# A change to a kernel

A Trainium2 kernel in raw Bass. Each change is traced through the code before it is run; then its result is given, and at the end why.

## The inputs

From the reference program:

~~~python
D_MODEL = 1024
BATCH = 1
SEQ = 256
DEPTH = 2
GRID_W = 64
CTX_LEN = 256
N_EVEN = (DEPTH + 1) // 2
N_ODD = DEPTH // 2
MLA_HEADS = 8
QK_NOPE_DIM = 64
QK_ROPE_DIM = 32
QK_HEAD_DIM = QK_NOPE_DIM + QK_ROPE_DIM
V_HEAD_DIM = 64
Q_LORA_RANK = 384
KV_LORA_RANK = 256
QK_SCALE = QK_HEAD_DIM ** -0.5
ROPE_BASE = 10000.0
BLOCK_Q = 128
CONV_GROUPS = 8
CONV_GROUP_DIM = 64
CONV_DIM = CONV_GROUPS * CONV_GROUP_DIM
CONV_WIDTH = 3
CONV_OFFSET = Q_LORA_RANK + KV_LORA_RANK + QK_ROPE_DIM
IN_PROJ_DIM = CONV_OFFSET + 3 * CONV_DIM
MIX_OUT_DIM = MLA_HEADS * V_HEAD_DIM + CONV_DIM
FOURIER_GROUPS = 4
FOURIER_GROUP_DIM = D_MODEL // FOURIER_GROUPS
D_FF = ((8 * D_MODEL + 3 * 256 - 1) // (3 * 256)) * 256
EPS = 1e-6
POOL_WINDOWS = (2, 4, 8, 16)
POOL_GROUP = 64
POOL_WIDTH = POOL_GROUP * len(POOL_WINDOWS)
ATTN_HEADS = 4
ATTN_HEAD_DIM = 64
ATTN_WIDTH = ATTN_HEADS * ATTN_HEAD_DIM
IDX_HEADS = 8
IDX_DIM = 64
TOPK_MAX = 256
Q_BLOCK = 128
HGRN_HEADS = 4
HGRN_EXPAND = 128
def setup_inputs(seed=0):
    out = dict(first_inputs(seed))
    for name, value in second_inputs(seed + 1).items():
        if name != "x":
            out[name + "_2"] = value
    return out
def setup_inputs(seed=0):
    import zlib
    import numpy as np
    out = dict(_drawn_inputs(seed))
    spreads = {}
    factors = {'ctx': 3.344,
     'norm2_g': 3.248,
     'q_norm_g': 8.0,
     'kv_norm_g': 8.0,
     'q_gain': 8.0,
     'k_gain': 8.0,
     'b_ada_2': 4.918,
     'pool_scale_2': 8.0,
     'hgrn_lb_2': 8.0,
     'hgrn_norm_g_2': 28.252,
     'rel_bias_2': 2.987}
    for name, (base, spread) in spreads.items():
        noise = np.random.default_rng([zlib.crc32(name.encode()), seed]).standard_normal(out[name].shape)
        drawn = base * np.exp(spread * noise) if base else spread * noise
        out[name] = __import__('jax').numpy.asarray(drawn.astype(out[name].dtype))
    for name, factor in factors.items():
        out[name] = (out[name] * factor).astype(out[name].dtype)
    return out
~~~

## The kernel

This version passes the check below. Parts that the changes do not touch are left out, as marked.

~~~python
from contextlib import ExitStack
import numpy as np
import concourse.bass as bass
from concourse import mybir
ALU = mybir.AluOpType
ACT = mybir.ActivationFunctionType
F32 = mybir.dt.float32
AX = mybir.AxisListType.X
P = 128
T = 256
D = 1024
KD = D // P
TT = T // P
FF = 2816
KF = FF // P
# ... lines 16 to 23 left out
AH, IH = 4, 8
TOPK = 64
BUCKETS, MAX_DIST = 32, 128
HH = 4
# ... lines 28 to 32 left out
SUBS = ["mla", "ffn", "fourier", "ffn", "ffn", "mix", "ffn", "ffn", "mix", "ffn"]
FIRST2 = 4
RAW = 4
MODC = 3 * D
ADA_N = MODC // P
FIRST_GATE = 2 * D // P
# ... lines 39 to 43 left out
ADA_IN_MLA = ADA_N - FIRST_GATE + ADA_N
ADA_IN_UNITS = [3, 2, 2, 3, 2, 0]
ADA_IN_CHUNKS = [[3] * 3 + [2] * 6, [2] * 9, [2] * 3 + [1] * 6, [3] * 2 + [2] * 7, [2] * 7 + [1] * 2, [0] * 9]
ADA_IN_RESULTS = [[2, 2, 2, 2, 2, 1, 2, 2]] * 5 + [[0] * 8]
ADA_IN_FOURIER = 9
ADA_IN_WF = [2, 2, 2, 1, 1, 1, 0, 0]
# ... lines 50 to 55 stand in the diff
SLOTS = 3
SLOT = 4096
NBANK = 3
HF, HQ, QI, KI, AQ, AK, HG = 0, 4, 8, 12, 13, 15, 17
NPROJ = 21
LEVELS = [64, 32, 16, 8, 4]
LEVEL_STEPS = 2 + len(LEVELS)
HEAD_ORDER = [0, 2, 1, 3]
VC, NVEC = {}, 0
for _name, _n in (("norm_g", 32), ("q_norm", 3), ("kv_norm", 2), ("q_gain", 2), ("conv", 12), ("ln_g", 48),
                  ("ln_b", 48), ("pool_scale", 4), ("lb", 8), ("hgrn_norm", 8)):
    VC[_name] = NVEC
    NVEC += _n
FIRST_PHASE = {"mla": "in_a", "ffn": "w13", "fourier": "dft", "mix": "qi"}
# ... lines 70 to 73 left out
def build(nc, I, out, stop=10, dbg=None):
    subs = SUBS[:stop]
    with ExitStack() as ctx:
        def sb(name, shape):
            return ctx.enter_context(nc.sbuf_tensor(name, shape, F32))
        def sem(name):
            return ctx.enter_context(nc.semaphore(name))
        ring = [sb(f"ring{i}", [P, SLOT]) for i in range(SLOTS)]
        ada_ring = [sb(f"ada_ring{i}", [P, D]) for i in range(ADA_SLOTS)]
        crow = sb("crow", [P, 2, D])
# ... lines 84 to 86 left out
        xc = sb("xc", [P, KD, T])
        sq = sb("sq", [P, KD, T])
# ... lines 89 to 94 left out
        yab = sb("yab", [P, 4, T])
        sil = sb("sil", [P, 2, T])
        sd = sb("sd", [P, T])
        rstd = sb("rstd", [P, T])
        bias = sb("bias", [P, AH, TT, T])
# ... lines 100 to 104 left out
        vec = sb("vec", [P, NVEC])
        small = sb("small", [P, 64])
        lbv = sb("lbv", [P, 8, HH])
        ones = sb("ones", [P, P])
        eps = sb("eps", [P, 2])
# ... lines 110 to 117 left out
        pstat = ctx.enter_context(nc.psum_tensor("pstat", [P, 512], F32))
        pa = [ctx.enter_context(nc.psum_tensor(f"small_ps{i}", [P, 512], F32)) for i in range(4)]
# ... lines 120 to 149 left out
        s_deviation = sem("deviation")
        s_dve_chain = sem("dve_chain")
# ... lines 152 to 188 left out
        s_mean_sums = sem("mean_sums")
# ... lines 190 to 212 left out
        s_tiles_added = sem("tiles_added")
        s_fold_ready = sem("fold_ready")
        s_fold_squares = sem("fold_squares")
# ... lines 216 to 241 left out
        s_mixer_tables_dma = sem("mixer_tables_dma")
        s_weights_ready = sem("weights_ready")
        s_weights_turned = sem("weights_turned")
        s_weights_turned_taken = sem("weights_turned_taken")
        s_x_centred = sem("x_centred")
        s_x_dma = sem("x_dma")
# ... lines 248 to 253 stand in the diff
            followed[key] = followed.get(key, 0) + times * (16 if s.num in by_dma else 1)
            return followed[key]
        by_dma = {x.num for x in (s_bias_dma, s_bias_rows_dma, s_cols_dma, s_ctx_dma, s_result_dma, s_tables_dma, s_bucket_tables_dma, s_x_dma,
                                      s_crow_dma, s_crow2_dma)}
        phases, takes, unit0, unit_end = [], [], {}, []
# ... lines 259 to 269 left out
        for s, kind in enumerate(subs):
# ... lines 271 to 279 left out
            elif kind == "fourier":
                phase(s, "dft", I["dft"], 1, 4 * FREQ + 6 * T, 12, "a")
                phase(s, "wf", I["w_f"], 2, 4096, 8, "d")
            elif kind == "ffn":
                phase(s, "w13", I["w13"][nf], KF // 2, 4096, KF, "d")
# ... lines 285 to 310 left out
        def taken(u):
            who, n = takes[u]
            return (s_taken_by_act if who == "a" else s_taken_by_dve), n
# ... lines 314 to 342 left out
        def tiles_scaled(s):
            return KD * (2 + sum(n and (folded(n) or n < FIRST2) for n in range(s + 1)))
# ... lines 345 to 407 left out
        def _(sp):
            for dst, src in ((sil[0:BUCKETS], I["onehot"]), (work[0:BUCKETS], I["relb"])):
                sp.dma_start(dst, src).then_inc(s_bucket_tables_dma, 16)
            sp.dma_start(cols[:], I["cols"]).then_inc(s_cols_dma, 16)
            sp.dma_start(crow[:, 0], I["crow"][:, 0]).then_inc(s_crow_dma, 16)
            sp.dma_start(ctx_row, I["crow_ctx"]).then_inc(s_crow_dma, 16)
            for n in range(FIRST_N):
                src = I["ada_pe"][BY_PE.index(n)] if n in BY_PE else I["ada_first"][n]
                sp.dma_start(first_weights(n), src).then_inc(s_ada_first_dma[n], 16)
                if n == 2:
                    for dst, src in ((vec[:], I["vec"]), (ada_b[:], I["ada_b"]), (ident[:], I["ident"]),
                                     (rope_rows, I["rope_rows"]), (gain_rows, I["gain_rows"])):
                        sp.dma_start(dst, src).then_inc(s_tables_dma, 16)
                if n == 3:
                    sp.dma_start(x[:], I["x"]).then_inc(s_x_dma, 16)
            def load(ph, i, j):
                n, slot = ph.first + j, (ph.first + j) % SLOTS
                if not isinstance(i, int):
                    sp.wait_ge(s_unit, i * SLOTS * ph.per + (ph.unit0 + (j + 1 - SLOTS) * ph.per))
                elif i * SLOTS + n >= SLOTS:
                    sp.wait_ge(s_unit, unit_end[i * SLOTS + n - SLOTS])
                sp.dma_start(ring[slot][:, 0:ph.cols], ph.src[i * SLOTS + j]).then_inc(s_weights[slot], 16)
            for ph in phases:
# ... lines 431 to 433 left out
                if ph.name == (0, "in_a"):
                    sp.dma_start(rec[:, 8:16], I["ctx"]).then_inc(s_ctx_dma, 16)
                    sp.dma_start(crow[:, 1], I["crow"][:, 1]).then_inc(s_crow2_dma, 16)
                if whole > 1:
                    with sp.Fori(1, whole) as i:
# ... lines 439 to 442 left out
                if ph.name == (0, "in_b"):
                    for dst, src in ((masks[:], I["masks"]), (causal[:], I["causal"]), (poolw[:], I["poolw"])):
                        sp.dma_start(dst, src).then_inc(s_mixer_tables_dma, 16)
                if ph.name == (0, "wo"):
                    sp.wait_ge(s_rope_tables_used, nth(sp, s_rope_tables_used))
                    sp.wait_ge(s_bias_rows_dma, nth(sp, s_bias_rows_dma, AH))
                    for a in range(AH):
                        for tt in range(TT):
                            at = 255 - P * tt
# ... lines 452 to 458 stand in the diff
        def _(pool):
            pool.memset(ones[:], 1.0).then_inc(s_fills, 1)
            pool.memset(eps[:, 0:1], 1e-6).then_inc(s_fills, 1)
            pool.memset(eps[:, 1:2], 1e-5).then_inc(s_fills, 1)
            pool.wait_ge(s_ada_first_dma[FIRST_N - 1], 16)
            ada_issued = [0]
            def ada_issue(used):
                while ada_issued[0] < min(used + ADA_SLOTS, ADA_N * len(subs) - FIRST_GATE):
# ... lines 467 to 471 left out
            def combine(ph, f, j):
                n, done = ph.first + RAW // 2 + j, f * CHUNKS + j
                if j:
                    pool.wait_ge(s_fourth_product, done - 1)
                    pool.wait_ge(s_sixth_product, done)
                else:
                    pool.wait_ge(s_unit, ph.unit0 + 2)
                    if folded(ph.name[0]):
                        pool.wait_ge(s_x_scaled, tiles_scaled(ph.name[0]))
# ... lines 481 to 483 left out
                W(combined_weights(j, 0), b12, b11, ALU.subtract).then_inc(s_weights_combined, 1)
                W(combined_weights(j, 2), b22, b12, ALU.subtract).then_inc(s_weights_combined, 1)
                ada_issue(ada_before(f) + ADA_IN_UNITS[f] + sum(ADA_IN_CHUNKS[f][:j]))
            def combine_result(s, f, b):
# ... lines 488 to 492 left out
                elif b == 1:
# ... lines 494 to 499 left out
                W(combined_result(b, 0, pairs), b12, b11, ALU.subtract).then_inc(s_weights_combined, 1)
                W(combined_result(b, 2, pairs), b22, b12, ALU.subtract).then_inc(s_weights_combined, 1)
                ada_issue(ada_before(f) + ADA_IN_UNITS[f] + sum(ADA_IN_CHUNKS[f]) + sum(ADA_IN_RESULTS[f][:b]))
            for s, kind in enumerate(subs):
# ... lines 504 to 512 left out
        def _(act):
# ... lines 514 to 528 left out
            def bias_rows_out():
                for a in range(AH):
                    act.wait_ge(s_bias_row_summed, nth(act, s_bias_row_summed))
                    rows = tok[:].rearrange("p a b -> p (a b)")[:, a * 512:(a + 1) * 512]
                    A(rows, pa[a][:], ACT.Copy).then_inc(s_bias_row_taken, 1)
# ... lines 534 to 539 left out
            def deviation(e=0):
                act.wait_ge(s_sums_over_features, nth(act, s_sums_over_features))
                A(sd[:], pstat[:, 0:T], ACT.Sqrt, scale=1.0 / D, bias=eps[:, e:e + 1]).then_inc(s_deviation, 1)
            def squares(dst, src, last_unit=None):
                for k in range(0, KD, 2):
                    if last_unit is not None:
                        act.wait_ge(*taken(last_unit - (KD - 1) + k + 1))
                    A(dst[:, k:k + 2], src[:, k:k + 2], ACT.Square).then_inc(s_squares, 1)
            def col(name, n=0):
                return vec[:, VC[name] + n:VC[name] + n + 1]
            def fold_in(s, before):
                centred = s > FIRST2
                if s < len(subs):
                    act.wait_ge(s_fold_ready, nth(act, s_fold_ready))
                if s < len(subs):
                    for k in range(KD):
                        act.wait_ge(*taken(before - (KD - 1) + k))
                        A(fold[:, k, 0:T], x[:, k], ACT.Copy, scale=fold_gain[:, k:k + 1]).then_inc(s_folded, 1)
                        if not centred and k % 2:
                            A(sq[:, k - 1:k + 1], x[:, k - 1:k + 1], ACT.Square).then_inc(s_fold_squares, 1)
                if centred:
                    for k in range(0, KD, 2):
                        act.wait_ge(s_x_centred, nth(act, s_x_centred))
                        A(sq[:, k:k + 2], xc[:, k:k + 2], ACT.Square).then_inc(s_fold_squares, 1)
                deviation(1 if centred else 0)
            def h_from_scaled():
                for k in range(KD):
                    act.wait_ge(s_x_scaled, nth(act, s_x_scaled))
                    A(h[:, k], xc[:, k], ACT.Identity, scale=fold_gain[:, k:k + 1],
                      bias=fold_shift[:, k:k + 1]).then_inc(s_h_ready, 1)
            def mla(s):
                u = unit0[s, "in_a"]
                def latent(u, parts, squared):
# ... lines 573 to 579 left out
                    A(squared, lin[u % NBANK][:, 0:n * T].rearrange("p (a b) -> p a b", a=n),
                      ACT.Square).then_inc(s_taken_by_act, 1)
# ... lines 582 to 584 left out
                def key_squares(j):
# ... lines 586 to 588 left out
                    A(k_square(j), pa[j][:].rearrange("p (h d) -> p h d", d=NOPE), ACT.Square).then_inc(s_key_squares, 1)
                def key_deviation(j):
                    act.wait_ge(s_key_sums, j + 1)
                    A(k_sd[:, 8 * j:8 * j + 8], k_sd[:, 8 * j:8 * j + 8], ACT.Sqrt, scale=1.0 / QKD,
                      bias=eps[:, 0:1]).then_inc(s_key_deviation, 1)
# ... lines 594 to 614 left out
                A(proj[:, 20, 0:P], lin[(u + 4) % NBANK][:, 0:P], ACT.Square).then_inc(s_taken_by_act, 1)
                for n in range(4):
# ... lines 617 to 621 left out
                    A(q_square(n), q, ACT.Square).then_inc(s_query_squares, 1)
# ... lines 623 to 629 left out
                A(q_sd, q_sd, ACT.Sqrt, scale=1.0 / QKD, bias=eps[:, 0:1]).then_inc(s_query_deviation, 1)
# ... lines 631 to 657 left out
                for n in range(2 * MLA_H + 1):
                    if n < 2 * MLA_H:
# ... lines 660 to 662 left out
                        A(p, lin[n % NBANK][:], ACT.Exp, scale=q_scale[:, 8 * tt + a:8 * tt + a + 1],
                          bias=small[:, 16 + n % 2:17 + n % 2],
# ... lines 665 to 676 left out
            def mix(s):
# ... lines 678 to 690 left out
                def exp_level(n):
                    act.wait_ge(s_exponents, nth(act, s_exponents))
                    A(xc[:, 4:8], xc[:, 0:4], ACT.Exp).then_inc(s_level_exps, 1)
                    if n == 6:
                        A(xc[:, 0:4], xc[:, 0:4], ACT.Exp, scale=-1.0).then_inc(s_level_exps, 1)
# ... lines 696 to 712 left out
                act.wait_ge(*taken(um + 3))
                A(rec[:, 0:4], proj[:, HF:HF + 4], ACT.Sigmoid, scale=-1.0).then_inc(s_sigmoid_z, 1)
                pair(um + 4, HQ)
                act.wait_ge(s_key_capped, nth(act, s_key_capped))
                A(proj[:, HF:HF + 4], proj[:, HF:HF + 4], ACT.Ln, scale=-1.0, bias=1.0).then_inc(s_log_forget, 1)
                pair(um + 5, HQ + 2)
                act.wait_ge(*taken(um + 5))
# ... lines 720 to 726 left out
                A(sq[:, 4:6], pa[0][:].rearrange("p (a b) -> p a b", a=2), ACT.Copy).then_inc(s_far_scores, 1)
# ... lines 728 to 772 left out
                A(rec[:, 4:8], rec[:, 0:4], ACT.Square).then_inc(s_recurrence_squares, 1)
                gate_logits(6)
                for n in range(2):
                    act.wait_ge(s_recurrence_sums, nth(act, s_recurrence_sums))
                    ins = A(rec[:, 8 + 2 * n:10 + 2 * n], pa[2 + n][:].rearrange("p (a b) -> p a b", a=2), ACT.Sqrt,
                            scale=1.0 / P, bias=eps[:, 0:1])
                ins.then_inc(s_recurrence_deviation, 1)
                gate_logits(7)
                act.wait_ge(*taken(ug + 7))
# ... lines 782 to 786 left out
            for s, kind in enumerate(subs):
# ... lines 788 to 800 left out
                if not folded(s):
                    act.wait_ge(s_modulation_ready, nth(act, s_modulation_ready))
                    for k in range(KD):
                        shift, scale = mod[:, k:k + 1], mod[:, 8 + k:9 + k]
                        if s < FIRST2:
                            act.wait_ge(s_x_scaled, nth(act, s_x_scaled))
                            A(h[:, k], xc[:, k], ACT.Identity, bias=shift).then_inc(s_h_ready, 1)
                        else:
                            act.wait_ge(*taken(before - (KD - 1) + k))
                            A(h[:, k], x[:, k], ACT.Identity, scale=scale, bias=shift).then_inc(s_h_ready, 1)
                if kind == "mla":
# ... lines 812 to 815 left out
                    for k in range(KD):
                        act.wait_ge(s_x_scaled, nth(act, s_x_scaled))
                        ins = A(rec[:, k], rec[:, 8 + k], ACT.Identity, bias=modc[:, k:k + 1])
# ... lines 819 to 822 left out
                if kind == "ffn":
                    u0 = unit0[s, "w13"]
                    f = ffn_before(s)
                    for n in range(RAW):
                        if n >= 2:
                            act.wait_ge(*taken(u0 + n - 2))
                        if folded(s) and n < RAW:
                            act.wait_ge(s_raw_scaled, nth(act, s_raw_scaled))
                            A(sil[:, n % 2], raw_pair(n)[:, 0], ACT.Silu, bias=raw_shift(n, 0)).then_inc(s_silu, 1)
                            if n == 0:
                                h_from_scaled()
                            if n == 2 and s > FIRST2:
                                for k in range(KD):
                                    A(x[:, k], xc[:, k], ACT.Identity, scale=next_gain[:, k:k + 1],
                                      bias=next_shift[:, k:k + 1]).then_inc(s_base_made, 1)
                        else:
                            act.wait_ge(s_unit, (u0 + n) + 1)
                            A(sil[:, n % 2], lin[(u0 + n) % NBANK][:, 0:T], ACT.Silu).then_inc(s_silu, 1)
                    for j in range(CHUNKS + 1):
# ... lines 842 to 846 left out
                        if j:
# ... lines 848 to 851 left out
                            A(big[:, at:at + 2], pstat[:].rearrange("p (a b) -> p a b", a=2), ACT.Copy).then_inc(s_hidden_kept, 1)
# ... lines 853 to 857 left out
                    A(result_kept, product_bank(s, 1, HALF), ACT.Copy).then_inc(s_result_kept, 1)
                if kind == "fourier":
                    u = unit0[s, "dft"]
                    for n in range(8):
                        take(u + n, [(spectrum(n), 0, 2 * FREQ, 0, P)])
                    for n in range(4):
# ... lines 864 to 871 stand in the diff
        @block.vector
        def _(dve):
            V = nc.vector
            def col(name, n=0):
                return vec[:, VC[name] + n:VC[name] + n + 1]
            ada_blocks = [0]
            def ada(n):
                for _ in range(n):
                    m = ada_blocks[0]
                    ada_blocks[0] += 1
                    if m >= ADA_N * len(subs) - FIRST_GATE:
                        return
                    s, b = divmod(m + FIRST_GATE, ADA_N)
                    if s == FIRST2 and b == 0:
# ... lines 886 to 888 left out
                    V.tensor_tensor_reduce(w, w, crow[:, 0 if s < FIRST2 else 1],
# ... lines 890 to 892 left out
            def combine_h(s):
# ... lines 894 to 897 left out
                V.tensor_tensor(s3, a11, a21, ALU.subtract).then_inc(s_h_combined, 1)
                dve.wait_ge(s_h_combined, nth(dve, s_h_combined))
                V.tensor_tensor(s2, s1, a11, ALU.subtract).then_inc(s_h_combined, 1)
                dve.wait_ge(s_h_combined, nth(dve, s_h_combined, 2))
                V.tensor_tensor(s4, a12, s2, ALU.subtract).then_inc(s_h_combined, 1)
                nth(dve, s_h_combined)
            def combine_twice(s, j):
# ... lines 905 to 907 left out
                V.tensor_tensor(combined_weights(j, 1), b22, combined_weights(j, 0), ALU.subtract).then_inc(s_weights_combined_twice, 1)
                dve.wait_ge(s_weights_combined_twice, nth(dve, s_weights_combined_twice))
                V.tensor_tensor(combined_weights(j, 3), b21, combined_weights(j, 1), ALU.subtract).then_inc(s_weights_combined_twice, 1)
                nth(dve, s_weights_combined_twice)
            def combine_result_twice(s, b):
# ... lines 913 to 916 left out
                V.tensor_tensor(t2, result_quarter(slot, 3, PAIRS[b]), t1, ALU.subtract).then_inc(s_weights_combined_twice, 1)
                dve.wait_ge(s_weights_combined_twice, nth(dve, s_weights_combined_twice))
                V.tensor_tensor(t4, result_quarter(slot, 2, PAIRS[b]), t2, ALU.subtract).then_inc(s_weights_combined_twice, 1)
                nth(dve, s_weights_combined_twice)
            def combine_hidden(sums4, a11, a12, a21, a22):
                s1, s2, s3, s4 = sums4
                V.tensor_tensor(s1, a22, a21, ALU.add).then_inc(s_hidden_combined, 1)
                V.tensor_tensor(s3, a11, a21, ALU.subtract).then_inc(s_hidden_combined, 1)
                dve.wait_ge(s_hidden_combined, nth(dve, s_hidden_combined))
                V.tensor_tensor(s2, s1, a11, ALU.subtract).then_inc(s_hidden_combined, 1)
                dve.wait_ge(s_hidden_combined, nth(dve, s_hidden_combined, 2))
                V.tensor_tensor(s4, a12, s2, ALU.subtract).then_inc(s_hidden_combined, 1)
                nth(dve, s_hidden_combined)
            def combine_first_hidden(s):
                dve.wait_ge(*taken(unit0[s, "w13"] + RAW - 1))
# ... lines 932 to 1019 left out
            def fold_gains(s):
                dve.wait_ge(s_h_ready, KD * s)
                shift, scale = ada_b[:, s, 0:8], ada_b[:, s, 8:16]
                g = VC["norm_g"] + 8 * s if s < FIRST2 else VC["ln_g"] + 8 * (s - FIRST2 - 1)
                V.scalar_tensor_tensor(fold_gain, scale, 1.0, vec[:, g:g + 8], ALU.add, ALU.mult).then_inc(s_dve_chain, 1)
                if s < FIRST2:
                    V.tensor_copy(fold_shift, shift).then_inc(s_dve_chain, 1)
                else:
# ... lines 1028 to 1030 left out
                    V.scalar_tensor_tensor(fold_shift, scale, 1.0, vec[:, b:b + 8], ALU.add, ALU.mult).then_inc(s_dve_chain, 1)
                    dve.wait_ge(s_dve_chain, nth(dve, s_dve_chain, 2))
                    V.tensor_tensor(fold_shift, fold_shift, shift, ALU.add).then_inc(s_dve_chain, 1)
                dve.wait_ge(s_dve_chain, nth(dve, s_dve_chain, 2 if s < FIRST2 else 1))
                if s > FIRST2:
                    V.tensor_copy(fold[:, :, T + 1:T + 2], fold_gain.unsqueeze(2))
                V.tensor_copy(fold[:, :, T:T + 1], fold_shift.unsqueeze(2)).then_inc(s_fold_ready, 1)
            def fold_statistics(s):
                if s > FIRST2:
                    dve.wait_ge(s_mean_sums, nth(dve, s_mean_sums))
                    if s < len(subs):
                        V.tensor_scalar(minus_mean, pa[2][:, 0:T], -1.0 / D, None, ALU.mult).then_inc(s_dve_chain, 1)
                        dve.wait_ge(s_dve_chain, nth(dve, s_dve_chain))
                    for k in range(0, KD, 2):
                        ps = pa[2][:, 0:T].unsqueeze(1).broadcast_to([P, 2, T])
                        V.scalar_tensor_tensor(xc[:, k:k + 2], ps, -1.0 / D, x[:, k:k + 2],
                                               ALU.mult, ALU.add).then_inc(s_x_centred, 1)
                    dve.wait_ge(s_x_centred, nth(dve, s_x_centred, 4))
                dve.wait_ge(s_fold_squares, nth(dve, s_fold_squares, 4))
                V.tensor_tensor(sq[:, 0:4], sq[:, 0:4], sq[:, 4:8], ALU.add).then_inc(s_dve_chain, 1)
                dve.wait_ge(s_dve_chain, nth(dve, s_dve_chain))
                V.tensor_tensor(sq[:, 0:2], sq[:, 0:2], sq[:, 2:4], ALU.add).then_inc(s_squares_added, 1)
                make_rstd(rstd[:])
            def scaled_tiles(s):
                for k in range(KD):
                    V.tensor_tensor(xc[:, k], (xc if s > FIRST2 else x)[:, k], rstd[:], ALU.mult).then_inc(s_x_scaled, 1)
            def next_tiles(s):
                if s > FIRST2:
                    dve.wait_ge(s_x_scaled, tiles_scaled(s))
                    for k in range(KD):
                        V.tensor_scalar(x[:, k], xc[:, k], next_gain[:, k:k + 1], next_shift[:, k:k + 1], ALU.mult, ALU.add)
            def raw_scaled(s, u, r, dst):
                dve.wait_ge(s_unit, u + 1)
                banks = (lin[u % NBANK], second_bank[r])
                if s < FIRST2:
                    for c in range(2):
                        V.tensor_copy(raw_shift(r, c), banks[c][:, T:T + 1])
                    for c in range(2):
                        ins = V.tensor_tensor(dst[:, c], banks[c][:, 0:T], rstd[:], ALU.mult)
                else:
# ... lines 1071 to 1076 left out
                    for c in range(2):
                        dve.wait_ge(s_dve_chain, nth(dve, s_dve_chain))
                        ins = V.tensor_tensor(dst[:, c], dst[:, c], rstd[:], ALU.mult)
                ins.then_inc(s_raw_scaled, 1)
            def modulation(s):
                if folded(s):
                    V.tensor_copy(mod[:, 16:24], ada_b[:, s, 16:24]).then_inc(s_dve_chain, 1)
                    dve.wait_ge(s_dve_chain, nth(dve, s_dve_chain))
                    if s > FIRST2:
                        V.tensor_scalar(mod[:, 16:24], mod[:, 16:24], 1.0, 0.5 if subs[s] == "ffn" else 1.0,
# ... lines 1087 to 1094 left out
                scale, gate = mod[:, 8:16], mod[:, 16:24]
                if s < FIRST2:
                    g = vec[:, VC["norm_g"] + 8 * s:VC["norm_g"] + 8 * s + 8]
# ... lines 1098 to 1102 left out
                    V.scalar_tensor_tensor(scale, scale, 1.0, g, ALU.add, ALU.mult).then_inc(s_modulation_ready, 1)
                    dve.wait_ge(s_modulation_ready, nth(dve, s_modulation_ready))
                else:
                    V.tensor_scalar(gate, gate, 1.0, 0.5 if subs[s] == "ffn" else 1.0, ALU.add, ALU.mult).then_inc(s_dve_chain, 1)
                    dve.wait_ge(s_dve_chain, nth(dve, s_dve_chain))
                    V.tensor_scalar(scale, scale, 1.0, None, ALU.add).then_inc(s_modulation_ready, 1)
                    dve.wait_ge(s_modulation_ready, nth(dve, s_modulation_ready))
            def make_rstd(dst):
                dve.wait_ge(s_deviation, nth(dve, s_deviation))
                V.reciprocal(dst, sd[:]).then_inc(s_rstd_made, 1)
                dve.wait_ge(s_rstd_made, nth(dve, s_rstd_made))
            def prepare_residual(s):
                if s + 1 < len(subs):
# ... lines 1116 to 1121 stand in the diff
                u0 = unit0[s, name]
                for m in range(KD):
                    dve.wait_ge(s_unit, u0 + m + 1)
# ... lines 1125 to 1137 stand in the diff
            def mla(s):
                u = unit0[s, "in_a"]
                ada(ADA_BEFORE_KEYS - ADA_BEFORE_CONTEXT)
                dve.wait_ge(s_ada_used, ADA_N - FIRST_GATE)
                V.tensor_tensor(mod[:, 16:24], sums[:, 0, 16:24], ada_b[:, 0, 16:24], ALU.add).then_inc(s_dve_chain, 1)
                dve.wait_ge(s_dve_chain, nth(dve, s_dve_chain))
# ... lines 1144 to 1154 left out
                spare = [yab[:, i].rearrange("p (n d) -> p n d", d=ROPE) for i in range(2)]
                dve.wait_ge(*taken(u + 4))
# ... lines 1157 to 1160 left out
                k_gain = gain_rows.rearrange("p (w c d) -> p w c d", w=2, c=2)[:, 1, 0].unsqueeze(1)
                V.tensor_tensor(kpe[:, 2:4], kpe[:, 2:4], k_gain.broadcast_to([P, 2, ROPE]), ALU.mult).then_inc(s_dve_chain, 1)
                dve.wait_ge(s_dve_chain, nth(dve, s_dve_chain))
                for n in range(4):
# ... lines 1165 to 1168 left out
                    if half:
                        dve.wait_ge(*taken(unit0[s, "uq"] + n))
                        v = q_tok[:, tt, :, NOPE:QKD]
                        tab = [rope_tab[:, 0, tt, c].unsqueeze(1).broadcast_to([P, MLA_H, ROPE]) for c in range(2)]
# ... lines 1173 to 1190 left out
                def key_normed(j):
# ... lines 1192 to 1201 left out
                    V.tensor_tensor(k_tok(j)[:, :, 0:NOPE], pa[j][:].rearrange("p (h d) -> p h d", d=NOPE),
                                    rr.unsqueeze(2).broadcast_to([P, MLA_H, NOPE]), ALU.mult).then_inc(s_keys_normed, 1)
# ... lines 1204 to 1220 left out
                dve.wait_ge(*taken(unit0[s, "in_c1"] + 1))
# ... lines 1222 to 1239 left out
                for n in range(2 * MLA_H + 1):
# ... lines 1241 to 1254 left out
                    if n == 2:
                        dve.wait_ge(*taken(unit0[s, "in_c2"] + 1))
# ... lines 1257 to 1260 left out
            def mix(s):
# ... lines 1262 to 1349 left out
                for n in range(LEVEL_STEPS):
# ... lines 1351 to 1361 left out
                    else:
                        V.tensor_tensor(q_l, q, xc[:, 4:8], ALU.mult)
                        V.tensor_tensor(k_l, key, xc[:, 0:4], ALU.mult).then_inc(s_level_ready, 1)
# ... lines 1365 to 1369 left out
                for tt in range(TT):
# ... lines 1371 to 1378 left out
                    V.tensor_tensor(lg, lg, sil[:, tt].unsqueeze(1).broadcast_to([P, AH, T]), ALU.add).then_inc(s_dve_chain, 1)
# ... lines 1380 to 1400 left out
                for m in range(KD):
                    dve.wait_ge(s_unit, (u + 2 * m) + 1)
                    if m == 0:
                        dve.wait_ge(*taken(u - 1))
# ... lines 1405 to 1411 left out
                    dve.wait_ge(*taken(u + 2 * m + 1))
# ... lines 1413 to 1417 left out
            def tables_and_bounds():
# ... lines 1419 to 1425 left out
                V.tensor_tensor(qk_gain[0:NOPE], vec[0:NOPE, VC["q_gain"]:VC["q_gain"] + 1],
                                vec[0:NOPE, VC["q_gain"] + 1:VC["q_gain"] + 2], ALU.mult).then_inc(s_dve_chain, 1)
                dve.wait_ge(s_dve_chain, nth(dve, s_dve_chain))
                lb = [vec[:, VC["lb"] + HH * l:VC["lb"] + HH * l + HH] for l in range(DEPTH)]
                V.tensor_tensor(lbv[:, 0], lb[0], lb[1], ALU.max).then_inc(s_dve_chain, 1)
                dve.wait_ge(s_dve_chain, nth(dve, s_dve_chain))
                V.tensor_tensor(lbv[:, 1], lb[0], lbv[:, 0], ALU.subtract).then_inc(s_dve_chain, 1)
                dve.wait_ge(s_dve_chain, nth(dve, s_dve_chain))
                V.tensor_tensor(lbv[:, 2], lb[1], lbv[:, 0], ALU.subtract).then_inc(s_dve_chain, 1)
                dve.wait_ge(s_dve_chain, nth(dve, s_dve_chain))
                V.tensor_copy(lbv[:, 3], lbv[:, 0]).then_inc(s_bound_logits, 1)
            def bounds_finished():
                dve.wait_ge(s_bound_exps, nth(dve, s_bound_exps))
                V.tensor_tensor(lbv[:, 3], lbv[:, 1], lbv[:, 2], ALU.add).then_inc(s_dve_chain, 1)
                dve.wait_ge(s_dve_chain, nth(dve, s_dve_chain))
                V.reciprocal(lbv[:, 4], lbv[:, 3]).then_inc(s_dve_chain, 1)
                dve.wait_ge(s_dve_chain, nth(dve, s_dve_chain))
                V.tensor_tensor(lbv[:, 1:3], lbv[:, 1:3], lbv[:, 4:5].broadcast_to([P, 2, HH]), ALU.mult).then_inc(s_dve_chain, 1)
                dve.wait_ge(s_dve_chain, nth(dve, s_dve_chain))
                V.tensor_tensor(lbv[:, 5], lbv[:, 1], lbv[:, 2], ALU.add).then_inc(s_dve_chain, 1)
                dve.wait_ge(s_dve_chain, nth(dve, s_dve_chain))
                V.tensor_tensor(lbv[:, 6], lbv[:, 1], lbv[:, 1], ALU.subtract).then_inc(s_dve_chain, 1)
                dve.wait_ge(s_dve_chain, nth(dve, s_dve_chain))
                V.tensor_tensor(lbv[:, 7], lbv[:, 5], lbv[:, 1], ALU.subtract).then_inc(s_dve_chain, 1)
                dve.wait_ge(s_dve_chain, nth(dve, s_dve_chain))
                V.tensor_scalar(lbv[:, 6:8], lbv[:, 6:8], -1.0, 1.0, ALU.mult, ALU.add).then_inc(s_dve_chain, 1)
                dve.wait_ge(s_dve_chain, nth(dve, s_dve_chain))
            for s, kind in enumerate(subs):
# ... lines 1454 to 1467 left out
                if folded(s):
                    u0 = unit0[s, FIRST_PHASE[kind]]
# ... lines 1470 to 1474 left out
                elif s < FIRST2:
                    for k in range(KD):
                        V.scalar_tensor_tensor(xc[:, k], x[:, k], mod[:, 8 + k:9 + k], rstd[:], ALU.mult, ALU.mult)\
                         .then_inc(s_x_scaled, 1)
# ... lines 1479 to 1482 left out
                if kind == "mla":
                    ada(ADA_BEFORE_CONTEXT)
                    make_rstd(yab[:, 0])
                    for k in range(KD):
                        V.scalar_tensor_tensor(rec[:, 8 + k], rec[:, 8 + k], modc[:, 8 + k:9 + k], yab[:, 0],
                                               ALU.mult, ALU.mult).then_inc(s_x_scaled, 1)
# ... lines 1489 to 1494 left out
                if kind == "ffn":
                    ffn = ffn_before(s)
                    u0 = unit0[s, "w13"]
                    for n in range(RAW):
                        if folded(s) and n < RAW:
                            if n:
                                raw_scaled(s, u0 + n, n, raw_pair(n))
# ... lines 1502 to 1505 left out
                        else:
                            dve.wait_ge(s_silu, ffn * RAW + n + 1)
                            V.tensor_tensor(big[:, n], sil[:, n % 2], lin[(u0 + n) % NBANK][:, T:2 * T],
# ... lines 1509 to 1521 left out
                    prepare_residual(s)
                    results(s)
                    residual(s, "w2")
                if kind == "mix":
                    mix(s)
# ... lines 1527 to 1534 stand in the diff
            def slot_of(ph, i, j):
                n = ph.first + j
                pe.wait_ge(s_weights[n % SLOTS], (i + (n // SLOTS + 1)) * 16)
                return ring[n % SLOTS]
            def bank(u, i=0, per=0):
                if isinstance(i, int):
                    u, i = u + i * per, 0
                    if u >= NBANK:
                        pe.wait_ge(*taken(u - NBANK))
                    return lin[u % NBANK]
                s, n = taken(u - NBANK)
                pe.wait_ge(s, i * per + n)
                return lin[u % NBANK]
            def tile_sum(dst, w, at, nk, rhs, m=P, step=None):
                for k in range(nk):
                    lo = at + k * (step or m)
                    ins = mm(dst, w[:, lo:lo + m], rhs(k), start=k == 0, stop=k == nk - 1)
                return ins
            def over_features(src, nk, dst):
                for k in range(nk):
                    ins = mm(dst, ones[:], src(k), start=k == 0, stop=k == nk - 1)
                return ins
            def squares_summed():
                for k in range(KD):
                    if k % 2 == 0:
                        pe.wait_ge(s_squares, nth(pe, s_squares))
                    ins = mm(pstat[:, 0:T], ones[:], sq[:, k], start=k == 0, stop=k == KD - 1)
# ... lines 1562 to 1568 left out
            def folded_squares_summed():
                pe.wait_ge(s_squares_added, nth(pe, s_squares_added))
                for k in range(2):
                    ins = mm(pstat[:, 0:T], ones[:], sq[:, k], start=k == 0, stop=k == 1)
                ins.then_inc(s_sums_over_features, 1)
            def mean_summed():
                pe.wait_ge(s_tiles_added, nth(pe, s_tiles_added, KD - 1))
                mm(pa[2][:, 0:T], ones[:], rstd[:], start=True, stop=True).then_inc(s_mean_sums, 1)
            def raw_unit(ph, r):
# ... lines 1578 to 1580 left out
                for c, dst in enumerate((b, second_bank[raw_number[0]])):
# ... lines 1582 to 1640 left out
            def turn_hidden(s, j):
                f = ffn_before(s)
                pe.wait_ge(*taken(unit0[s, "w13"] + RAW + 2 * j + 1))
# ... lines 1644 to 1651 left out
            def gate_and_up(s):
                ph, f = by_name[s, "w13"], ffn_before(s)
                u0, before = ph.unit0, ffn_before(s) * CHUNKS
# ... lines 1655 to 1661 left out
                for j in range(CHUNKS):
# ... lines 1663 to 1668 left out
                    else:
                        pe.wait_ge(*taken(u0 + 2))
# ... lines 1671 to 1677 left out
                    else:
                        pe.wait_ge(*taken(u0 + RAW - 1))
# ... lines 1680 to 1685 left out
            def results(s):
# ... lines 1687 to 1689 left out
                def turn_results(i):
                    pe.wait_ge(s_result_added, 7 * (f + 1))
                    if i:
                        pe.wait_ge(*taken(u + 2 * i - 1))
                    for m in (2 * i, 2 * i + 1):
                        for tt, tokens in enumerate((result_sum(m // 3), result_sum(2 + m // 3))):
                            at = m % 2 * T + tt * P
                            ins = turn(pstat[:, at:at + P], tokens[:, m % 3 * P:m % 3 * P + P])
                    ins.then_inc(s_unit, 2)
                pe.wait_ge(s_first_gate, before + CHUNKS)
                pe.wait_ge(*taken(u13 + RAW - 1))
                for b, pairs in enumerate(PAIRS):
# ... lines 1702 to 1710 left out
                    def part(product, stationary, moving):
                        out = product_bank(s, product, HALF)
                        for p in range(pairs):
                            ins = mm(out, stationary(pair + p), moving[:, p * HALF:(p + 1) * HALF],
# ... lines 1715 to 1722 left out
                    if b == 0:
                        pe.wait_ge(*taken(u13 + RAW + 2 * CHUNKS - 2))
# ... lines 1725 to 1735 left out
                    part(4, lambda n: big[:, 2 * n + 1, P:T], t4).then_inc(s_result_block, 1)
                    pair += pairs
                ph = by_name[s, "w2d"]
                for m in (6, 7):
                    w = slot_of(ph, 0, m - 6)
                    pe.wait_ge(s_result_added, 7 * f + (2, 7)[m - 6])
# ... lines 1742 to 1747 stand in the diff
            def mla(s):
                hc = rec[:, 0:8]
                u = unit0[s, "in_a"]
                lat, con = h_tile, (lambda k: hc[:, k])
                w = slot_of(by_name[s, "in_a"], 0, 0)
                b = bank(u)
# ... lines 1754 to 1766 left out
                for j in range(4):
                    for k in range(KD):
                        ins = mm(b[:, j * ROPE:(j + 1) * ROPE], (lat, con)[j // 2](k)[:, j % 2 * P:j % 2 * P + P],
# ... lines 1770 to 1772 left out
                kv_sq = sq[:, 3:7].rearrange("p (k t) c -> p k (t c)", t=2)
                pe.wait_ge(*taken(u + 1))
                w = slot_of(by_name[s, "uq"], 0, 0)
                for n in range(4):
                    tt, half = n // 2, n % 2
                    b = bank(unit0[s, "uq"] + n)
                    for k in range(KQ):
                        at = k * MLA_H * QKD + half * 4 * QKD
                        ins = mm(b[:, 0:4 * QKD], cq[:, k, tt * P:tt * P + P], w[:, at:at + 4 * QKD],
                                 start=k == 0, stop=k == KQ - 1)
                    ins.then_inc(s_unit, 1)
                pe.wait_ge(*taken(u + 3))
                for tt in range(TT):
                    for k in range(KQ):
                        mm(pstat[:, tt:tt + 1], sq[:, k, tt * P:tt * P + P], ones[:, 0:1], start=k == 0, stop=k == KQ - 1)
                for j in range(4):
                    for k in range(KKV):
                        ins = mm(pstat[:, 2 + j:3 + j], kv_sq[:, k, j * P:j * P + P], ones[:, 0:1],
# ... lines 1791 to 1840 left out
                pe.wait_ge(*taken(unit0[s, "in_c2"] + 1))
                def logits(n):
# ... lines 1843 to 1846 left out
                    mm(lin[n % NBANK][:], q, kh[:, a], start=True, stop=True).then_inc(s_logits, 1)
# ... lines 1848 to 1890 left out
            def fourier(s):
# ... lines 1892 to 1901 left out
                pe.wait_ge(*taken(u + 7))
# ... lines 1903 to 1910 left out
                pe.wait_ge(*taken(u + 11))
            def mix(s):
# ... lines 1913 to 1972 left out
                pe.wait_ge(*taken(unit0[s, "mkey"] + 1))
# ... lines 1974 to 1989 left out
                pe.wait_ge(*taken(unit0[s, "mtok0"] + 1))
# ... lines 1991 to 1998 left out
                pe.wait_ge(*taken(unit0[s, "pool"]))
# ... lines 2000 to 2039 left out
                pe.wait_ge(*taken(unit0[s, "mtok1"] + 2))
# ... lines 2041 to 2059 left out
                for m in range(KD):
# ... lines 2061 to 2064 left out
                    tile_sum(b[:, 0:T], w, at, 2, lambda k: yab[:, k])
                    tile_sum(b[:, T:2 * T], w, at + 2 * P, 2, lambda k: yab[:, 2 + k]).then_inc(s_unit, 1)
                    b = bank(ph.unit0 + 2 * m + 1)
                    tile_sum(b[:, 0:T], w, at + 4 * P, 4, lambda k: rec[:, k]).then_inc(s_unit, 1)
            def bias_rows_made():
                pe.wait_ge(s_bucket_tables_dma, nth(pe, s_bucket_tables_dma, 2))
                for a in range(AH):
                    rb = work[0:BUCKETS].rearrange("p a b -> p (a b)")[:, a * P:(a + 1) * P]
                    mm(pa[a][:], rb, sil[0:BUCKETS].rearrange("p a b -> p (a b)"),
                       start=True, stop=True).then_inc(s_bias_row_summed, 1)
            pe.wait_ge(s_fills, nth(pe, s_fills, 3))
            for s, kind in enumerate(subs):
# ... lines 2077 to 2085 left out
                elif s < FIRST2 and not folded(s):
# ... lines 2087 to 2097 left out
                        raw_unit(ph, r)
                    if not folded(s):
                        for b in range(RAW // 2):
                            pairs(ph, b // SLOTS, b % SLOTS, 2, h_tile)
                    gate_and_up(s)
                    results(s)
# ... lines 2104 to 2111 stand in the diff
    out = {}
    inv = 1.0 / (10000.0 ** (np.arange(0, ROPE // 2, 2) / (ROPE // 2)))
    rope = np.zeros((T, 2, 2, 2, 8))
    for half, pos in enumerate((t // 64, t % 64)):
        ang = (pos[:, None].astype(f) * inv[None, :].astype(f)).astype(f)
        rope[:, 0, half, 0], rope[:, 0, half, 1] = np.cos(ang), np.cos(ang)
# ... lines 2118 to 2125 left out
    S, U = i[:, None], i[None, :]
# ... lines 2127 to 2131 left out
    for g, w in enumerate((2, 4, 8, 16)):
# ... lines 2133 to 2234 left out
    I = {k: nc.dram_tensor(f"in_{k}", a.shape, mybir.dt.from_np(a.dtype), kind="ExternalInput").ap()
         for k, a in laid.items()}
# ... lines 2237 to 2241 left out
~~~

## The check

Each version is built for the chip and then run in the instruction-level simulator with its race detector on. The run must end, and the outputs must be finite and agree with the reference within bounds. A version can fail by a data race, a semaphore race, a deadlock, NaN or inf, wrong values, a read of memory that it has not written, or a refusal by the build. The simulator fills memory that was never written with NaN and refuses most reads of bytes that still belong to an earlier tile.

## Change 1, to the kernel above

~~~diff
--- before.py
+++ after.py
@@ -50,6 +50,7 @@
 FREQ = T // 2 + 1
 ADA_PER_FFN = [a + sum(b) + sum(c) for a, b, c in zip(ADA_IN_UNITS, ADA_IN_CHUNKS, ADA_IN_RESULTS)]
 CHUNKS = KF // 2 - RAW // 2
+FINAL_BY_ACT = 6
 PAIRS = [2, 2, 2, 2, 2, 1]
 HALF = 3 * P
 HIDDEN_SUMS = 4 + 4 * CHUNKS
@@ -248,6 +249,13 @@
         s_x_new = sem("x_new")
         s_x_scaled = sem("x_scaled")
         s_base_made = sem("residual_base_made")
+        s_final_parts = sem("final_parts")
+        s_final_mean = sem("final_mean")
+        s_final_mean_taken = sem("final_mean_taken")
+        s_final_square = sem("final_square_of_mean")
+        s_final_squares = sem("final_squares")
+        s_final_variance = sem("final_variance")
+        s_final_tiles = sem("final_tiles")
         followed = {}
         def nth(eng, s, times=1):
             key = (str(eng.engine), s.num)
@@ -452,7 +460,10 @@
                             src = bias_rows[a, at:at + P * 511].rearrange("(p s) -> p s", s=511)[:, 0:T]
                             sp.dma_start(bias[:, a, tt, :], src).then_inc(s_bias_dma, 16)
             for k in range(0, KD, 2):
-                sp.wait_ge(s_x_new, k + 2)
+                if k < FINAL_BY_ACT:
+                    sp.wait_ge(s_x_new, k + 2)
+                else:
+                    sp.wait_ge(s_final_tiles, KD - FINAL_BY_ACT)
                 sp.dma_start(out[:, k:k + 2], x[:, k:k + 2]).then_inc(s_result_dma, 16)
             sp.wait_ge(s_result_dma, nth(sp, s_result_dma, KD // 2))
         @block.gpsimd
@@ -864,8 +875,19 @@
                         take(u + 8 + n, [(h[:, 2 * n:2 * n + 2], 0, 512, 0, P)])
                 if kind == "mix":
                     mix(s)
-            fold_in(len(subs), None)
-            for k in range(KD):
+            for k in range(0, KD - 2, 2):
+                act.wait_ge(s_x_centred, nth(act, s_x_centred))
+                A(sq[:, k:k + 2], xc[:, k:k + 2], ACT.Square).then_inc(s_fold_squares, 1)
+            act.wait_ge(s_x_centred, nth(act, s_x_centred))
+            A(sq[:, KD - 2], xc[:, KD - 2], ACT.Square).then_inc(s_fold_squares, 1)
+            A(lbv[:, 0, 0:1], eps[:, 1:2], ACT.Sqrt)
+            act.wait_ge(s_x_centred, nth(act, s_x_centred))
+            A(sq[:, KD - 1], xc[:, KD - 1], ACT.Square).then_inc(s_fold_squares, 1)
+            act.wait_ge(s_final_mean_taken, 1)
+            A(sq[:, 2], sq[:, 3], ACT.Square).then_inc(s_final_square, 1)
+            act.wait_ge(s_final_variance, 1)
+            A(sd[:], sq[:, 4], ACT.Sqrt, bias=eps[:, 1:2]).then_inc(s_deviation, 1)
+            for k in range(FINAL_BY_ACT):
                 g, b = VC["ln_g"] + 8 * (len(subs) - 1 - FIRST2) + k, VC["ln_b"] + 8 * (len(subs) - 1 - FIRST2) + k
                 act.wait_ge(s_x_scaled, nth(act, s_x_scaled))
                 A(x[:, k], xc[:, k], ACT.Identity, scale=vec[:, g:g + 1], bias=vec[:, b:b + 1]).then_inc(s_x_new, 1)
@@ -1116,6 +1138,51 @@
                     keep_modulation(s + 1)
                 if folded(s + 1):
                     fold_gains(s + 1)
+            most = (KD - 1) * P
+            final_sum, final_squares = yab[:, 0], yab[:, 1]
+            def final_first_tiles():
+                dve.wait_ge(s_mean_sums, nth(dve, s_mean_sums))
+                for k in range(0, KD - 2, 2):
+                    V.scalar_tensor_tensor(xc[:, k:k + 2], pa[2][:, 0:T].unsqueeze(1).broadcast_to([P, 2, T]), -1.0 / most,
+                                           x[:, k:k + 2], ALU.mult, ALU.add).then_inc(s_x_centred, 1)
+                V.scalar_tensor_tensor(xc[:, KD - 2], pa[2][:, 0:T], -1.0 / most, x[:, KD - 2],
+                                       ALU.mult, ALU.add).then_inc(s_x_centred, 1)
+                V.scalar_tensor_tensor(final_sum, pa[2][:, 0:T], -1.0 / P, rstd[:], ALU.mult, ALU.add).then_inc(s_dve_chain, 1)
+                nth(dve, s_x_centred, 4)
+                dve.wait_ge(s_fold_squares, nth(dve, s_fold_squares, 4))
+                for n, (a, b) in enumerate(((sq[:, 0:2], sq[:, 2:4]), (sq[:, 0:2], sq[:, 4:6]), (sq[:, 0], sq[:, 1]))):
+                    V.tensor_tensor(a, a, b, ALU.add).then_inc(s_dve_chain, 1)
+                    dve.wait_ge(s_dve_chain, nth(dve, s_dve_chain, 1 if n else 2))
+                V.tensor_tensor(final_squares, sq[:, 0], sq[:, KD - 2], ALU.add).then_inc(s_dve_chain, 1)
+                dve.wait_ge(s_dve_chain, nth(dve, s_dve_chain))
+            def final_last_tile(u):
+                dve.wait_ge(*taken(u))
+                V.scalar_tensor_tensor(xc[:, KD - 1], pa[2][:, 0:T], -1.0 / most, x[:, KD - 1],
+                                       ALU.mult, ALU.add).then_inc(s_x_centred, 1)
+                dve.wait_ge(s_x_centred, nth(dve, s_x_centred))
+                V.tensor_tensor(final_sum, final_sum, xc[:, KD - 1], ALU.add).then_inc(s_final_parts, 1)
+                dve.wait_ge(s_fold_squares, nth(dve, s_fold_squares))
+                V.tensor_tensor(final_squares, final_squares, sq[:, KD - 1], ALU.add).then_inc(s_final_parts, 1)
+            def final_norm():
+                mean = sq[:, 3].unsqueeze(1).broadcast_to([P, 2, T])
+                dve.wait_ge(s_final_mean, 1)
+                V.tensor_scalar(sq[:, 3], pstat[:, 0:T], -1.0 / D, None, ALU.mult).then_inc(s_final_mean_taken, 1)
+                dve.wait_ge(s_final_mean_taken, 1)
+                for k in range(0, KD, 2):
+                    V.tensor_tensor(xc[:, k:k + 2], xc[:, k:k + 2], mean, ALU.add).then_inc(s_x_centred, 1)
+                    if k == 0:
+                        dve.wait_ge(s_final_square, 1)
+                        dve.wait_ge(s_final_squares, 1)
+                        V.scalar_tensor_tensor(sq[:, 4], pa[3][:, 0:T], 1.0 / D, sq[:, 2],
+                                               ALU.mult, ALU.subtract).then_inc(s_final_variance, 1)
+                dve.wait_ge(s_x_centred, nth(dve, s_x_centred, 4))
+                make_rstd(rstd[:])
+                for k in range(KD):
+                    V.tensor_tensor(xc[:, k], xc[:, k], rstd[:], ALU.mult).then_inc(s_x_scaled, 1)
+                dve.wait_ge(s_x_scaled, tiles_scaled(len(subs)) + KD)
+                for k in range(FINAL_BY_ACT, KD):
+                    g, b = VC["ln_g"] + 8 * (len(subs) - 1 - FIRST2) + k, VC["ln_b"] + 8 * (len(subs) - 1 - FIRST2) + k
+                    V.tensor_scalar(x[:, k], xc[:, k], vec[:, g:g + 1], vec[:, b:b + 1], ALU.mult, ALU.add).then_inc(s_final_tiles, 1)
             def residual(s, name):
                 if name != "w2":
                     prepare_residual(s)
@@ -1125,13 +1192,17 @@
                     added = pstat[:, m % 2 * T:m % 2 * T + T] if name == "w2" and m < 6 else lin[(u0 + m) % NBANK][:, 0:T]
                     V.scalar_tensor_tensor(x[:, m], added, mod[:, 16 + m:17 + m], x[:, m],
                                            ALU.mult, ALU.add).then_inc(s_taken_by_dve, 1)
-                    if s >= FIRST2 and m:
+                    if s + 1 == len(subs) and m == KD - 1:
+                        final_last_tile(u0 + m)
+                    elif s >= FIRST2 and m:
                         dve.wait_ge(*taken(u0 + m))
                         before = x[:, 0] if m == 1 else rstd[:]
                         V.tensor_tensor(rstd[:], before, x[:, m], ALU.add).then_inc(s_tiles_added, 1)
                         dve.wait_ge(s_tiles_added, nth(dve, s_tiles_added))
                     if name == "wf":
                         ada(ADA_IN_WF[m])
+                    if s + 1 == len(subs) and m == KD - 2:
+                        final_first_tiles()
                     if name == "w2" and m in (1, 3):
                         ada(ADA_IN_RESULTS[ffn_before(s)][6 + m // 2])
                 dve.wait_ge(*taken(u0 + KD - 1))
@@ -1527,8 +1598,7 @@
                     residual(s, "wout")
                 if s + 1 < len(subs):
                     modulation(s + 1)
-            fold_statistics(len(subs))
-            scaled_tiles(len(subs))
+            final_norm()
         @block.tensor
         def _(pe):
             mm = nc.tensor.matmul
@@ -1742,6 +1812,9 @@
                     for k in range(KF):
                         if m == 6 and k in (8, 14, 20):
                             turn_results((k - 8) // 6)
+                        if s + 1 == len(subs) and m == KD - 1 and k == KF // 2:
+                            pe.wait_ge(s_tiles_added, nth(pe, s_tiles_added, KD - 2))
+                            mm(pa[2][:, 0:T], ones[:], rstd[:], start=True, stop=True).then_inc(s_mean_sums, 1)
                         ins = mm(lin[(u + m) % NBANK][:, 0:T], w[:, k * P:(k + 1) * P], big[:, k], start=k == 0, stop=k == KF - 1)
                     ins.then_inc(s_unit, 1)
                 pe.wait_ge(*taken(u + 5))
@@ -2104,8 +2177,9 @@
                 if kind == "mix":
                     mix(s)
                     project(s, "wout", merged_tile)
-            mean_summed()
-            folded_squares_summed()
+            for n, done in enumerate((s_final_mean, s_final_squares)):
+                pe.wait_ge(s_final_parts, n + 1)
+                mm((pstat, pa[3])[n][:, 0:T], ones[:], yab[:, n], start=True, stop=True).then_inc(done, 1)
 def tables():
     f = np.float32
     t = np.arange(T)
~~~

### Trace

1. Hunks in order.
   - `FINAL_BY_ACT = 6`, and seven new semaphores.
   - SP: output pairs k=0,2,4 wait on `s_x_new`; k=6 waits for `s_final_tiles` 2.
   - ACT: `fold_in(len(subs), None)` is replaced by squares of `xc` into `sq`, a dummy Sqrt into `lbv[:, 0, 0:1]`, a square of the mean, `sd`, and six output tiles.
   - DVE: `final_first_tiles`, `final_last_tile` and `final_norm` touch `xc`, `yab[:, 0:2]`, `sq`, `rstd`, `x`, `pa[2]`, `pa[3]` and `pstat`.
   - `residual`: two hooks for s=9, at m=6 and m=7.
   - DVE tail: `final_norm()` replaces the two old calls.
   - PE: a mean matmul into `pa[2]` inside unit m=7 at k=11, then two sums at the end.

2. Arithmetic. At m=6 `rstd` holds x0+...+x6. The ones matmul gives S over 7·128 = 896 features, and `most` = 896, so `xc` = x − S/896. `final_sum` is `rstd` − S/128. Seven tiles each lose S/896, which is S/128, so it equals the sum of the seven centred tiles. Adding `xc[:, 7]` and summing over partitions gives D·d, with d the remaining mean. `sq[:, 3]` = −d, `xc += −d`, `sq[:, 2]` = d², `sq[:, 4]` = sum/D − d². `sd` adds 1e-5 from `eps[:, 1:2]` under the root. The formula is right.

3. Can PE's wait inside m=7 hang? It asks `nth(pe, s_tiles_added, KD - 2)`, six more. Residuals s=4..8 give 7 each, which matches the `KD - 1` of `mean_summed`. For s=9, m=0 adds none, m=1..6 add six, and m=7 takes the new branch. DVE's m=6 needs `s_unit` u0+7, which PE posts when its m=6 group ends, before m=7 starts. `s_tiles_added` is posted before `final_first_tiles` is entered, so DVE's wait on `s_mean_sums` does not block it. No cycle.

4. Does the inserted matmul disturb the open group? The group is in `lin[(u + m) % NBANK]`; the insertion targets `pa[2]`, a separate [P, 512] fp32 tensor that fills a 2 KiB bank. The Trainium skill limits a `first_mm` clear to the bank of its own output, so the partial sum in `lin` survives. Could `pa[2]` still hold a product being read? At m=7 PE has already waited `s_result_added` 7*f+7, so every result addition of this layer is in.

5. DVE at m=6. x0..x6 are written; the `taken(u0 + m)` waits of m=1..6 are cumulative and close the reads of `x`. `rstd` is closed by the `s_tiles_added` wait. Overwriting `xc` while PE finishes m=7 is safe as far as printed: that unit reads `w`, `big`, `ones` and `rstd`. `rstd` is next written in `make_rstd`, long after the `s_mean_sums` wait. `yab` and `sq` are written after PE's m=6 completed; their layout aliases in this layer are left out, but the printed m=7 operands include neither.

6. `s_x_centred` from base b. DVE posts b+1..b+4 (pairs 0,2,4, then tile 6); `nth(dve, s_x_centred, 4)` only advances the count. ACT waits b+1, b+2, b+3, then b+4, then b+5 for tile 7. `final_last_tile` posts b+5 and waits b+5. `final_norm` posts b+6..b+9 and waits four more. All counts agree, and DVE alone increments.

7. `s_fold_squares` from base c. ACT posts three pairs and tile 6, c+4, then tile 7, c+5. DVE waits c+4, then c+5. The first chain wait is two, for `final_sum` and the first addition. Then each in-place addition is waited on: `sq0:2 += sq2:4`, `+= sq4:6`, `sq0 += sq1`, `final_squares = sq0 + sq6`. The Trainium skill warns that consecutive Vector instructions do not make a read-after-write safe; each dependence has its wait.

8. Dummy `A(lbv[:, 0, 0:1], eps[:, 1:2], ACT.Sqrt)`: shape [P,1] to [P,1], value sqrt(1e-5), finite. Does anything still use `lbv[:, 0]`? The printed readers are in `tables_and_bounds`, DVE work whose chain waits precede the DVE increment that ACT has just waited for. Nothing printed reads it later.

9. `final_last_tile`: `taken(u0+7)` closes x7, `s_x_centred` closes `xc7`, and `s_final_parts` becomes 1 and then 2. PE waits 1 and writes `pstat`, then waits 2 and writes `pa[3]`. `pstat`'s DVE reads at m≤5 precede. `pa[3]`'s layer use is covered as `pa[2]`'s was.

10. `final_norm`. `sq[:, 3]` is written after its old read was waited on; ACT's square into `sq[:, 2]` waits for `s_final_mean_taken`. `xc` in-place additions follow ACT's squares through c+5. The variance instruction has one PSUM input and one SBUF input, which is legal, and waits on `s_final_square` and `s_final_squares`. ACT waits on `s_final_variance`, then posts `s_deviation`, one increment as the removed `deviation` did. `make_rstd` takes its next count.

11. The explicit value `tiles_scaled(len(subs)) + KD`. The function sums n over `range(11)`, so it asks `folded(10)`. `folded` stands in left-out lines. If it is false for 10, the value is all earlier tiles plus the eight final ones, which is right. If it is true, the wait is eight too high and DVE hangs; an unguarded index would stop the build. The added `+ KD` fits a definition that excludes the end. The printed lines do not decide it, so no fault is found here.

12. Outputs. ACT makes x0..x5 after successive `s_x_scaled` counts. DVE makes x6 and x7 after all eight, and posts `s_final_tiles` 2. SP waits 2, 4, 6 on `s_x_new`, then 2. The sums match, and four DMAs still match `KD // 2`. Both halves use the same `ln_g` and `ln_b` columns as the old code.

13. Weighing. The riskiest new access is the `pa[2]` write inside m=7, closed by `s_result_added` at 7*f+7 and by `s_tiles_added`. The open risk is the `tiles_scaled(len(subs))` count of step 11. No fault follows from the printed lines, so the expected result is a pass.

Verdict before the run: it passes the check (chance of passing: 77 in 100).

### Result

The version passed the check. It also gave the right result on a Trainium2 chip.

## Why change 1 passed

A near version failed with a data race:

~~~text
PsumBankConflict: PSUM bank conflict (core 0): Activation READ(pstat) and the earlier DVE READ(pstat) both use PSUM bank 3, partitions 0-31, and nothing orders them: the earlier instruction is DVE instruction #2456 and engine Activation is only synchronized with DVE instructions through #2454.
[cut]
~~~

From that version to this one:

~~~diff
--- before.py
+++ after.py
@@ -252,4 +252,5 @@
         s_final_parts = sem("final_parts")
         s_final_mean = sem("final_mean")
+        s_final_mean_taken = sem("final_mean_taken")
         s_final_square = sem("final_square_of_mean")
         s_final_squares = sem("final_squares")
@@ -883,6 +884,6 @@
             act.wait_ge(s_x_centred, nth(act, s_x_centred))
             A(sq[:, KD - 1], xc[:, KD - 1], ACT.Square).then_inc(s_fold_squares, 1)
-            act.wait_ge(s_final_mean, 1)
-            A(sq[:, 2], pstat[:, 0:T], ACT.Square, scale=1.0 / D).then_inc(s_final_square, 1)
+            act.wait_ge(s_final_mean_taken, 1)
+            A(sq[:, 2], sq[:, 3], ACT.Square).then_inc(s_final_square, 1)
             act.wait_ge(s_final_variance, 1)
             A(sd[:], sq[:, 4], ACT.Sqrt, bias=eps[:, 1:2]).then_inc(s_deviation, 1)
@@ -1164,9 +1165,10 @@
                 V.tensor_tensor(final_squares, final_squares, sq[:, KD - 1], ALU.add).then_inc(s_final_parts, 1)
             def final_norm():
-                mean = pstat[:, 0:T].unsqueeze(1).broadcast_to([P, 2, T])
+                mean = sq[:, 3].unsqueeze(1).broadcast_to([P, 2, T])
                 dve.wait_ge(s_final_mean, 1)
+                V.tensor_scalar(sq[:, 3], pstat[:, 0:T], -1.0 / D, None, ALU.mult).then_inc(s_final_mean_taken, 1)
+                dve.wait_ge(s_final_mean_taken, 1)
                 for k in range(0, KD, 2):
-                    V.scalar_tensor_tensor(xc[:, k:k + 2], mean, -1.0 / D, xc[:, k:k + 2],
-                                           ALU.mult, ALU.add).then_inc(s_x_centred, 1)
+                    V.tensor_tensor(xc[:, k:k + 2], xc[:, k:k + 2], mean, ALU.add).then_inc(s_x_centred, 1)
                     if k == 0:
                         dve.wait_ge(s_final_square, 1)
@@ -1178,5 +1180,5 @@
                 for k in range(KD):
                     V.tensor_tensor(xc[:, k], xc[:, k], rstd[:], ALU.mult).then_inc(s_x_scaled, 1)
-                dve.wait_ge(s_x_scaled, tiles_scaled(len(subs)))
+                dve.wait_ge(s_x_scaled, tiles_scaled(len(subs)) + KD)
                 for k in range(FINAL_BY_ACT, KD):
                     g, b = VC["ln_g"] + 8 * (len(subs) - 1 - FIRST2) + k, VC["ln_b"] + 8 * (len(subs) - 1 - FIRST2) + k
~~~

The place most easily broken is the bank of `pstat` after `s_final_mean`. The mean matmul leaves its result there, and both Scalar and Vector need that mean.

In the near version ACT waited on `s_final_mean` and squared `pstat[:, 0:T]`, while DVE, released by the same semaphore, read `pstat` through `mean` in every trip of its loop. ACT's read and DVE's read at k=0 had a common predecessor and no order between them; the later trips follow DVE's wait on `s_final_square`. The message says so: "Activation READ(pstat) and the earlier DVE READ(pstat)", with ACT synchronized only through DVE #2454 while the read is #2456 (the `xc` update at k=0, the only trip before that wait).

The rule comes from the message, and the Trainium skill's PSUM page agrees: two engines on one bank and quadrant collide, Scalar read against Vector read included.

Now `V.tensor_scalar(sq[:, 3], pstat[:, 0:T], -1.0 / D, None, ALU.mult)` is the only reader of that mean in PSUM. ACT waits `s_final_mean_taken` and reads `sq[:, 3]`, as do DVE's additions. Two engines may read SBUF together. `pa[3]` has one reader, DVE's variance instruction. The chip run was right too.

The trace in hindsight. Step 10 comes closest: it quotes the wait on `s_final_mean_taken`, but treats it as value order and never asks who else reads `pstat`'s bank. Step 13 names `pa[2]` as the riskiest access; the near run broke at `pstat`.

Step 8 is false in "DVE work whose chain waits precede": the last printed reader, `V.tensor_copy(lbv[:, 3], lbv[:, 0])`, posts `s_bound_logits` and has no chain wait.

The pass settles step 11's doubt: the wait `tiles_scaled(len(subs)) + KD` is reached and orders the reads. The `+ KD` is a second difference from the near version, and the message shown reports nothing about it. It also settles, in the simulator, the aliases of steps 4, 5 and 9, which rested on left-out lines. The other recounts hold.

To carry over. When a result in one PSUM bank gains a second consumer on another engine, check that the two reads are ordered with each other, not merely both after the matmul; copying it once to SBUF removes the question.
